# A change to a kernel

A Trainium2 kernel in Tile for eight cores. Each change is traced through the code before it is run; then its result is given, and at the end why.

## The inputs

From the reference program:

~~~python
D_MODEL = 1024
BATCH = 1
SEQ = 512
DEPTH = 2
N_A = DEPTH // 2
N_B = DEPTH - N_A
CONV_WIDTH = 3
N_HEADS = 8
HEAD_DIM = 64
V_DIM = 2 * HEAD_DIM
D_FF = 4 * D_MODEL
Q_BLOCK = 128
EPS = 1e-6
NEG_INF = -1e30
kernel_name = "yoco_shortconv_diffattn_trunk"
_drawn_inputs = setup_float32
def setup_float32(seed: int = 0) -> dict:
    key = jax.random.key(0)
    ks = jax.random.split(key, 24)
    f32 = jnp.float32
    def nrm(k, shape, scale):
        return jax.random.normal(k, shape, f32) * scale
    def gain(k, shape):
        return 1.0 + 0.02 * jax.random.normal(k, shape, f32)
    D = D_MODEL
    return {
        "x": jax.random.normal(ks[0], (BATCH, SEQ, D), f32),
        "a_norm": gain(ks[1], (N_A, D)),
        "a_w_in": nrm(ks[2], (N_A, D, 3 * D), D ** -0.5),
        "a_conv": nrm(ks[3], (N_A, CONV_WIDTH, D), CONV_WIDTH ** -0.5),
        "a_w_out": nrm(ks[4], (N_A, D, D), D ** -0.5),
        "kv_norm": gain(ks[5], (D,)),
        "w_kv": nrm(ks[6], (D, N_HEADS * 2 * HEAD_DIM + N_HEADS * V_DIM), D ** -0.5),
        "k_norm": gain(ks[7], (HEAD_DIM,)),
        "b_norm": gain(ks[8], (N_B, D)),
        "w_q": nrm(ks[9], (N_B, D, N_HEADS * 2 * HEAD_DIM), D ** -0.5),
        "q_norm": gain(ks[10], (N_B, HEAD_DIM)),
        "lam_q1": nrm(ks[11], (N_B, HEAD_DIM), 0.1),
        "lam_k1": nrm(ks[12], (N_B, HEAD_DIM), 0.1),
        "lam_q2": nrm(ks[13], (N_B, HEAD_DIM), 0.1),
        "lam_k2": nrm(ks[14], (N_B, HEAD_DIM), 0.1),
        "sub_norm": gain(ks[15], (N_B, V_DIM)),
        "w_o": nrm(ks[16], (N_B, N_HEADS * V_DIM, D), (N_HEADS * V_DIM) ** -0.5),
        "mlp_norm": gain(ks[17], (DEPTH, D)),
        "w_up": nrm(ks[18], (DEPTH, D, D_FF), D ** -0.5),
        "w_down": nrm(ks[19], (DEPTH, D_FF, D), D_FF ** -0.5),
    }
def setup_float32(seed=0):
    import zlib
    import numpy as np
    out = dict(_drawn_inputs(seed))
    spreads = {}
    factors = {'kv_norm': 6.849,
     'k_norm': 8.0,
     'b_norm': 8.0,
     'q_norm': 8.0,
     'lam_k1': 3.357,
     'lam_q2': 3.85,
     'lam_k2': 5.641,
     'sub_norm': 8.0,
     'mlp_norm': 2.83}
    for name, (base, spread) in spreads.items():
        noise = np.random.default_rng([zlib.crc32(name.encode()), seed]).standard_normal(out[name].shape)
        drawn = base * np.exp(spread * noise) if base else spread * noise
        out[name] = __import__('jax').numpy.asarray(drawn.astype(out[name].dtype))
    for name, factor in factors.items():
        out[name] = (out[name] * factor).astype(out[name].dtype)
    return out
def setup_inputs():
    return {k: jnp.asarray(v).astype(jnp.bfloat16) for k, v in setup_float32(0).items()}
~~~

## The kernel

This version passes the check below. Lines that stand in the diff are not repeated here, as marked.

~~~python
import math
from concourse import mybir
import concourse.bass as bass
ALU = mybir.AluOpType
AF = mybir.ActivationFunctionType
AX = mybir.AxisListType
BF = mybir.dt.bfloat16
F32 = mybir.dt.float32
FP = mybir.dt.float16
ASC = 2.0 ** -8
CORES = ("core_a", "core_b", "hbm")
GROUPS = [list(range(8))]
EPS = 1e-6
LAM_INIT = 0.8 - 0.6 * math.exp(-0.3 * 1)
NEG = -1e30
H = 2
T = 256
D = 1024
def input_shard_spec():
    return {
        "a_w_out": (None, None, CORES),
        "w_q": (None, None, CORES),
        "w_o": (None, None, CORES),
        "w_up": (None, None, CORES),
        "w_down": (None, CORES, None),
    }
def kernel(tc, ins, outs):
    nc = tc.nc
    pid = nc.partition_id()
    V, S, PE, G, SP = nc.vector, nc.scalar, nc.tensor, nc.gpsimd, nc.sync
    with tc.sbuf_pool(name="const", bufs=1) as cp, \
         tc.sbuf_pool(name="wts", bufs=1) as wp, \
         tc.sbuf_pool(name="act", bufs=1) as ap, \
         tc.sbuf_pool(name="tmp", bufs=2) as tp, \
         tc.psum_pool(name="pmm", bufs=4) as pmm, \
         tc.psum_pool(name="ptr", bufs=2) as ptr, \
         tc.psum_pool(name="psm", bufs=2) as psm:
        xr = ap.tile([128, 4, D], BF, name="xr")
        xv = ins["x"][0].rearrange("(b p) f -> p b f", p=128)
        win = wp.tile([128, 8, 3, 128], BF, name="win", tag="win")
# ... lines 41 to 60 stand in the diff
        wdn = [wp.tile([128, 4, D], BF, name=f"wdn{l}") for l in range(2)]
        wqkvf = wp.tile([128, 8, 384], FP, name="wqkvf")
        wo_b = wp.tile([128, 8, 128], BF, name="wo_b")
        def late_rows():
            SP.dma_start(out=rowsB[0:8, :], in_=ins["kv_norm"][:].rearrange("(k p) -> k p", p=128))
            SP.dma_start(out=rowsB[8:16, :], in_=ins["b_norm"][0].rearrange("(k p) -> k p", p=128))
            SP.dma_start(out=rowsB[16:17, :], in_=ins["sub_norm"][:, :])
            for c in range(2):
                SP.dma_start(out=rowsB[17:18, c * 64:(c + 1) * 64], in_=ins["q_norm"][:, :])
                SP.dma_start(out=rowsB[18:19, c * 64:(c + 1) * 64], in_=ins["k_norm"][:].rearrange("(o d) -> o d", o=1))
            for n, nm in enumerate(("lam_q1", "lam_k1", "lam_q2", "lam_k2")):
                SP.dma_start(out=lamr[:, n, :], in_=ins[nm][:, :])
        def gated(out, in_, gate=None):
            if gate is not None:
                first = out[0:1, 0:1, 0:1] if len(out.shape) == 3 else out[0:1, 0:1]
                g1 = gate[0:1, 0:1]
                G.tensor_copy(out=first, in_=g1.unsqueeze(2) if len(out.shape) == 3 else g1)
            SP.dma_start(out=out, in_=in_)
        def load_up(l, cs, gate=None):
            u = kp(ins["w_up"][l])
            for c in cs:
                gated(wup[l][:, 2 * c:2 * c + 2, :], u[:, 2 * c:2 * c + 2, :], gate)
        def load_dn(l, cs, gate=None):
            d = kp(ins["w_down"][l])
            for c in cs:
                gated(wdn[l][:, c, :], d[:, c, :], gate)
        def load_qkv(gate=None):
            wqkv = wp.tile([128, 8, 384], BF, name="wqkv", tag="win")
            gated(wqkv[:, :, 0:128], kp(ins["w_q"][0]), gate)
            gated(wqkv[:, :, 128:256], kp(ins["w_kv"][:, own]), gate)
# ... lines 91 to 123 stand in the diff
                V.tensor_scalar(out=qg[sl, c:c + 1], in0=gainB[sl, 17:18], scalar1=gainB[sl, 18:19], scalar2=0.125,
                                op0=ALU.mult, op1=ALU.mult)
            V.tensor_scalar(out=subg[:], in0=gainB[:, 16:17], scalar1=1.0 - LAM_INIT, scalar2=None, op0=ALU.mult)
            lp = cp.tile([1, 2, 64], F32, name="lp")
            l2 = cp.tile([1, 2], F32, name="l2")
            l3 = cp.tile([1, 1], F32, name="l3")
            V.tensor_tensor(out=lp[:, 0, :], in0=lamr[:, 0, :], in1=lamr[:, 1, :], op=ALU.mult)
            V.tensor_tensor(out=lp[:, 1, :], in0=lamr[:, 2, :], in1=lamr[:, 3, :], op=ALU.mult)
            V.tensor_reduce(out=l2[:], in_=lp[:], axis=AX.X, op=ALU.add)
# ... lines 133 to 141 stand in the diff
                V.tensor_scalar(out=wqkvf[:, k, 128:384], in0=wqkv[:, k, 128:384], scalar1=gainB[:, k:k + 1],
                                scalar2=None, op0=ALU.mult)
        x0T = ap.tile([128, H, T], FP, name="x0T")
        u = ap.tile([128, 2 + H * T], F32, name="u")
        V.memset(u[:, 0:2], 0.0)
        kT = ap.tile([128, H * T], FP, name="kT")
        vt = ap.tile([128, 4, 128], FP, name="vt")
        def per_half(nm, shape, dt):
# ... lines 150 to 156 stand in the diff
        xg = [per_half(f"xg{i}_", [128, T], F32) for i in range(2)]
        gmine, gall = per_half("gmine", [128, T], FP), per_half("gall", [128, 8, T], FP)
        XDT = (FP, FP, BF)
        xm = [per_half(f"xm{i}_", [128, T], XDT[i]) for i in range(3)]
        xa = [per_half(f"xa{i}_", [128, 8, T], XDT[i]) for i in range(3)]
        sm_ = [per_half(f"ssm{i}_", [128, 2], F32) for i in range(3)]
        sa = [per_half(f"ssa{i}_", [128, 8, 2], F32) for i in range(3)]
        res = [per_half("res0_", [128, T], F32), xm[1], per_half("res2_", [128, T], F32)]
        PDT = (FP, BF)
        pm = [per_half("pm0_", [128, 8, T], FP), [None, None]]
        pa = [per_half(f"pa{i}_", [128, 8, T], PDT[i]) for i in range(2)]
        omine, oall = per_half("omine", [128, T], FP), per_half("oall", [128, 8, T], FP)
        fm, fa = per_half("fm", [128, 2, 128], BF), per_half("fa", [128, 2, 8, 128], BF)
        shared = [t for grp in (gall, oall, fa, *xa, *sa, *pa) for t in grp]
        evac_turn = [0]
        def evac(out, in_):
            evac_turn[0] ^= 1
            if evac_turn[0]:
                S.copy(out, in_)
            else:
                V.tensor_copy(out=out, in_=in_)
        nsem = 24
        with tc.collective(replica_groups=GROUPS, shared_outs=[t[:] for t in shared], sems=nsem) as cc:
            sems = list(cc.sems)
            def allgather(dst, src, pat="R p f -> S p R f"):
                s = sems.pop()
                n = cc.remote_dma_broadcast_einops(dst[:], src[:], remote_sem=s, repeat=pat)
                cc.wait_inc(s, n, acquire=[dst[:]])
            def alltoall(dst, src):
                s = sems.pop()
                n = cc.remote_dma_broadcast_einops(dst[:], src[:], remote_sem=s, rearrange="R p S f -> S p R f")
                cc.wait_inc(s, n, acquire=[dst[:]])
            def bcast(col):
                ps = psm.tile([128, 512], F32, name="sps")
                for b in range(2):
# ... lines 192 to 213 stand in the diff
                t = [ptr.tile([128, 1024], FP, name="tps") for _ in range(2)]
                for b in range(2):
                    for k in range(8):
                        o = (k % 4) * T + b * 128
                        PE.transpose(t[k // 4][:, o:o + 128], xns[h][:, b, k * 128:(k + 1) * 128], ident[:])
                return t
            def x_evac(h, t):
# ... lines 221 to 230 stand in the diff
                    PE.transpose(t[:, b * 128:(b + 1) * 128], xns[h][:, b, own], ident[:])
                return t
# ... lines 233 to 243 stand in the diff
            def gate_conv(h, cv, bb):
                vs = tp.tile([128, T], F32, name="vs")
                y = tp.tile([128, T], F32, name="y")
                bs = tp.tile([128, T], F32, name="bs")
# ... lines 248 to 257 stand in the diff
                allgather(gall[h], gmine[h])
            def stats_of(i, h):
                sq = tp.tile([128, T], BF, name="sq")
                S.activation(sq[:], res[i][h][:], AF.Square)
                sp = psm.tile([128, 512], F32, name="sps")
                for b in range(2):
                    PE.matmul(sp[:, b:b + 1], lhsT=sq[:, b * 128:(b + 1) * 128], rhs=onesb[:], start=True, stop=True)
                V.tensor_copy(out=sm_[i][h][:], in_=sp[:, 0:2])
                allgather(sa[i][h], sm_[i][h])
            def ms_of(i, h):
                ms = tp.tile([128, 2], F32, name="ms")
                V.tensor_reduce(out=ms[:], in_=sa[i][h][:].rearrange("p r b -> p b r"), axis=AX.X, op=ALU.add)
                V.scalar_tensor_tensor(out=ms[:], in0=ms[:], scalar=1.0 / D, in1=eph[h][:], op0=ALU.mult, op1=ALU.add)
                return ms
            def out_proj(w, src, res_in, rg, i, h, g):
                ps = psm.tile([128, 512], F32, name="sps")
                for k in range(8):
                    PE.matmul(ps[:, 0:T], lhsT=w[:, k, :], rhs=src[h][:, k, :], start=k == 0, stop=k == 7)
                V.scalar_tensor_tensor(out=xm[i][h][:], in0=ps[:, 0:T], scalar=g, in1=rg[:], op0=ALU.mult, op1=ALU.add)
                allgather(xa[i][h], xm[i][h])
                V.tensor_tensor(out=res[i][h][:], in0=ps[:, 0:T], in1=res_in, op=ALU.add)
            acts = {}
            def up(l, i, h, ms):
                if ms[0] == 0:
                    acts[l, h] = tp.tile([128, 4, T], PDT[l], name=f"a{l}", tag="a")
                a = acts[l, h]
                for m in ms:
                    z = pmm.tile([128, 512], F32, name="mm")
                    for k in range(8):
                        PE.matmul(z[:, 0:T], lhsT=wup[l][:, k, m * 128:(m + 1) * 128], rhs=xa[i][h][:, k, :],
                                  start=k == 0, stop=k == 7)
                    r = tp.tile([128, T], F32, name="relu")
                    S.activation(r[:], z[:, 0:T], AF.Relu, scale=ASC if l == 0 else 1.0)
                    V.tensor_tensor(out=a[:, m, :], in0=z[:, 0:T], in1=r[:], op=ALU.mult)
            def down(l, h, m2s):
                a = acts[l, h]
                if l == 1 and m2s[0] == 0:
                    pm[1][h] = ap.tile([128, 8, T], BF, name=f"pm1_{h}", tag=f"xnT{h}")
                for m2 in m2s:
                    z = pmm.tile([128, 512], F32, name="mm")
                    for mm in range(2):
                        m = 2 * m2 + mm
                        for k in range(4):
                            PE.matmul(z[:, mm * T:(mm + 1) * T], lhsT=wdn[l][:, k, m * 128:(m + 1) * 128],
                                      rhs=a[:, k, :], start=k == 0, stop=k == 3)
                    evac(pm[l][h][:, 2 * m2:2 * m2 + 2, :].rearrange("p m t -> p (m t)"), z[:])
                if m2s[-1] == 3:
                    alltoall(pa[l][h], pm[l][h])
            scales = {}
            def mlp_scale(l, i, h):
                ms = ms_of(i, h)
                V.reciprocal(out=ms[:], in_=ms[:])
                ps = bcast(ms)
                r2 = scales[l, h] = tp.tile([128, T], F32, name="r2")
                V.scalar_tensor_tensor(out=r2[:], in0=ps[:, 0:T], scalar=1.0 / ASC if l == 0 else 1.0, in1=R0[h][:],
                                       op0=ALU.mult, op1=ALU.mult)
            def mlp_sum(l, h):
                ps = psm.tile([128, 512], F32, name="sps")
                for r in range(8):
                    PE.matmul(ps[:, 0:T], lhsT=(ident if l == 0 else identb)[:], rhs=pa[l][h][:, r, :], start=r == 0,
                              stop=r == 7)
                t = tp.tile([128, T], F32, name="t2")
                V.tensor_tensor(out=t[:], in0=ps[:, 0:T], in1=scales[l, h][:], op=ALU.mult)
                return t
            def mlp0_out(h):
# ... lines 323 to 329 stand in the diff
                for k in range(8):
                    PE.matmul(z[:, 0:384], lhsT=xa[1][h][:, k, b * 128:(b + 1) * 128], rhs=wqkvf[:, k, :],
                              start=k == 0, stop=k == 7)
            def a_rx(h):
# ... lines 334 to 388 stand in the diff
                V.tensor_scalar(out=e0[:], in0=s0[:], scalar1=s0[:], scalar2=EPS, op0=ALU.mult, op1=ALU.mult)
            def a_pv(h, b):
                i = 2 * h + b
                n = (i + 1) * 128
                t = ptr.tile([128, 1024], FP, name="tps")
# ... lines 394 to 417 stand in the diff
                xo = tp.tile([128, T], FP, name="xo")
                V.tensor_tensor(out=xo[:], in0=t[:], in1=res[2][h][:], op=ALU.add)
                ft = ptr.tile([128, 1024], FP, name="tps")
                for b in range(2):
                    PE.transpose(ft[:, b * 128:(b + 1) * 128], xo[:, b * 128:(b + 1) * 128], ident[:])
                for b in range(2):
                    S.activation(fm[h][:, b, :], ft[:, b * 128:(b + 1) * 128], AF.Copy, scale=ir0[h][:, b:b + 1])
                allgather(fa[h], fm[h], "R p b f -> S p b R f")
                SP.dma_start(out=outs[0][0, h * T:(h + 1) * T, :].rearrange("(b p) f -> p b f", p=128),
# ... lines 427 to 436 stand in the diff
                S.copy(R0[0][:], rb[:, 0:T])
                load_up(0, (0,), xnT[0][:, 3, :])
                cv = pmm.tile([128, 512], F32, name="mm")
                bb = pmm.tile([128, 512], F32, name="mm")
# ... lines 441 to 446 stand in the diff
                x_own_evac(0, t)
                x_stats(1, False)
                x_scales(0)
                t = x_transpose(1)
                x_evac(1, t)
                rb = bcast(r0[1])
                S.copy(R0[1][:], rb[:, 0:T])
# ... lines 454 to 462 stand in the diff
                load_dn(0, (2, 3), gmine[1])
                stats_of(0, 0)
                x_own_evac(1, t)
# ... lines 466 to 480 stand in the diff
                up(0, 0, 1, (3,))
# ... lines 482 to 526 stand in the diff
                down(1, 0, (0, 1, 2, 3))
                up(1, 2, 1, (0, 1, 2))
                mlp_scale(1, 2, 1)
                finish(0)
                up(1, 2, 1, (3,))
                down(1, 1, (0, 1, 2, 3))
                finish(1)
~~~

## The check

Each version is built for the chip and then run in the instruction-level simulator with its race detector on. The run must end, and the outputs must be finite and agree with the reference within bounds. A version can fail by a data race, a semaphore race, a deadlock, NaN or inf, wrong values, a read of memory that it has not written, or a refusal by the build. The simulator fills memory that was never written with NaN and refuses most reads of bytes that still belong to an earlier tile. Tile gives a tile its slot at its first write; tiles of one tag take their slots in the order in which the code first writes them, while other ready work may be reordered; a deadlock over slots is found when the kernel is built. The race detector takes semaphore waits and drains, with what follows from them, as order. Queue order serves between TensorE's matmuls and transposes, except in the row-tile case below; on another engine it does not order a compute instruction's write after an earlier compute instruction's read, whatever the distance. It also counts as data races, when nothing orders them, two engines on one PSUM bank and 32-partition quadrant, reads included; two matmuls from different row tiles of one tiling mode into one bank and quadrant; and two Pool instructions in which different Q7 cores both read or both write the same 16 partitions, the cores being counted from each operand's start partition. A wait on an engine's compute instruction covers its earlier compute instructions. Most reads of SBUF or PSUM bytes last written under another tensor's name are refused, padding included.

## Change 1, to the kernel above

~~~diff
--- before.py
+++ after.py
@@ -41,20 +41,21 @@
         def kp(src):
             return src.rearrange("(k p) f -> p k f", p=128)
         own = bass.ds(pid * 128, 128)
-        rowsA = cp.tile([16, 128], BF, name="rowsA")
+        rowsN = cp.tile([8, 128], BF, name="rowsN")
+        rowsA = cp.tile([8, 128], BF, name="rowsA")
         rowsB = cp.tile([32, 128], BF, name="rowsB")
         lamr = cp.tile([1, 4, 64], BF, name="lamr")
         V.memset(rowsA[:], 0.0)
         V.memset(rowsB[:], 0.0)
-        S.dma_start(out=rowsA[0:8, :], in_=ins["a_norm"][0].rearrange("(k p) -> k p", p=128))
-        for b in range(2):
+        S.dma_start(out=rowsN[:], in_=ins["a_norm"][0].rearrange("(k p) -> k p", p=128))
+        for b in range(3):
             SP.dma_start(out=xr[:, b, :], in_=xv[:, b, :])
-        SP.dma_start(out=rowsA[8:10, :], in_=ins["mlp_norm"][:, own])
-        SP.dma_start(out=rowsA[10:13, :], in_=ins["a_conv"][0][:, own])
         for j in (1, 2, 0):
             SP.dma_start(out=win[:, :, j, :], in_=kp(ins["a_w_in"][0][:, bass.ds(pid * 128 + j * 1024, 128)]))
-        for b in range(2, 4):
-            SP.dma_start(out=xr[:, b, :], in_=xv[:, b, :])
+            if j == 1:
+                SP.dma_start(out=rowsA[0:2, :], in_=ins["mlp_norm"][:, own])
+                SP.dma_start(out=rowsA[2:5, :], in_=ins["a_conv"][0][:, own])
+        SP.dma_start(out=xr[:, 3, :], in_=xv[:, 3, :])
         wo_a = wp.tile([128, 8, 128], BF, name="wo_a")
         SP.dma_start(out=wo_a[:], in_=kp(ins["a_w_out"][0]))
         wup = [wp.tile([128, 8, 512], BF, name=f"wup{l}") for l in range(2)]
@@ -91,33 +92,36 @@
             gated(wqkv[:, :, 256:384], kp(ins["w_kv"][:, bass.ds(pid * 128 + 1024, 128)]), gate)
             return wqkv
         ident = cp.tile([128, 128], FP, name="ident")
+        identb = cp.tile([128, 128], BF, name="identb")
         identf = cp.tile([128, 128], F32, name="identf")
         maskn = cp.tile([128, 128], BF, name="maskn")
         onesb = cp.tile([128, 1], BF, name="onesb")
         onesr = cp.tile([1, 128], F32, name="onesr")
-        epst = cp.tile([128, 1], F32, name="epst")
-        V.memset(epst[:], EPS)
-        V.memset(onesb[:], 1.0)
-        V.memset(onesr[:], 1.0)
-        V.memset(identf[:], 1.0)
-        G.affine_select(out=identf[:], in_=identf[:], pattern=[[-1, 128]], compare_op=ALU.is_equal, fill=0.0,
-                        base=0, channel_multiplier=1)
-        V.tensor_copy(out=ident[:], in_=identf[:])
-        V.memset(maskn[:], 0.0)
-        G.affine_select(out=maskn[:], in_=maskn[:], pattern=[[-1, 128]], compare_op=ALU.is_ge, fill=NEG,
-                        base=0, channel_multiplier=1)
-        S.preload_act_table_set("natural_log_exp_and_others")
-        identb = cp.tile([128, 128], BF, name="identb")
-        V.tensor_copy(out=identb[:], in_=identf[:])
-        gainA = cp.tile([128, 16], F32, name="gainA")
+        zeros = cp.tile([128, 512], BF, name="zeros")
+        gainN = cp.tile([128, 8], F32, name="gainN")
+        gainA = cp.tile([128, 8], F32, name="gainA")
         gainB = cp.tile([128, 32], F32, name="gainB")
         qg = cp.tile([128, 2], F32, name="qg")
         subg = cp.tile([128, 1], F32, name="subg")
         neglam = cp.tile([128, 1], F32, name="neglam")
-        def late_consts(wqkv):
-            gps = ptr.tile([128, 1024], BF, name="tps")
-            PE.transpose(gps[:, 0:32], rowsB[:], identb[0:32, 0:32])
-            V.tensor_copy(out=gainB[:], in_=gps[:, 0:32])
+        def consts():
+            V.memset(identf[:], 1.0)
+            G.affine_select(out=identf[:], in_=identf[:], pattern=[[-1, 128]], compare_op=ALU.is_equal, fill=0.0,
+                            base=0, channel_multiplier=1)
+            V.memset(zeros[:], 0.0)
+            V.memset(maskn[:], 0.0)
+            V.memset(onesb[:], 1.0)
+            V.memset(onesr[:], 1.0)
+            V.tensor_copy(out=identb[:], in_=identf[:])
+            V.tensor_copy(out=ident[:], in_=identf[:])
+            G.affine_select(out=maskn[:], in_=maskn[:], pattern=[[-1, 128]], compare_op=ALU.is_ge, fill=NEG,
+                            base=0, channel_multiplier=1)
+        def transpose_rows(out, rows, n):
+            gps = psm.tile([128, 1024], BF, name="sps")
+            PE.transpose(gps[:, 0:n], rows[:], identb[0:n, 0:n])
+            S.copy(out[:], gps[:, 0:n])
+        def late_consts():
+            transpose_rows(gainB, rowsB, 32)
             V.memset(qg[:], 0.0)
             for c in range(2):
                 sl = slice(c * 64, (c + 1) * 64)
@@ -133,9 +137,12 @@
             S.activation(l2[:], l2[:], AF.Exp)
             V.tensor_scalar(out=l3[:], in0=l2[:, 1:2], scalar1=l2[:, 0:1], scalar2=-LAM_INIT, op0=ALU.subtract,
                             op1=ALU.add)
+            return l3
+        def late_lam(l3):
             lps = psm.tile([128, 512], F32, name="sps")
             PE.matmul(lps[:, 0:1], lhsT=onesr[:], rhs=l3[:], start=True, stop=True)
             V.tensor_copy(out=neglam[:], in_=lps[:, 0:1])
+        def fold_qkv(wqkv):
             for k in range(8):
                 V.tensor_scalar(out=wqkvf[:, k, 0:128], in0=wqkv[:, k, 0:128], scalar1=gainB[:, 8 + k:9 + k],
                                 scalar2=None, op0=ALU.mult)
@@ -150,7 +157,6 @@
             return [ap.tile(shape, dt, name=f"{nm}{h}") for h in range(H)]
         xnT = [ap.tile([128, 8, T], FP, name=f"xnT{h}", tag=f"xnT{h}") for h in range(H)]
         r0 = per_half("r0_", [128, 2], F32)
-        lr0 = per_half("lr0_", [128, 2], F32)
         ir0 = per_half("ir0_", [128, 2], F32)
         eph = per_half("eph", [128, 2], F32)
         R0 = per_half("R0_", [128, T], F32)
@@ -192,22 +198,22 @@
                     PE.matmul(ps[:, b * 128:(b + 1) * 128], lhsT=col[:, b:b + 1].to_broadcast([128, 128]),
                               rhs=identf[:], start=True, stop=True)
                 return ps
-            lnx = per_half("lnx", [128, 2], F32)
+            ms0 = per_half("ms0_", [128, 2], F32)
             xns = [None, None]
             def x_stats(h, split):
                 xn = xns[h] = tp.tile([128, 2, D], FP, name="xn")
-                ss = tp.tile([128, 2], F32, name="ss0")
                 for b in range(2):
                     junk = tp.tile([128, D], BF, name="junk")
                     xb = xr[:, 2 * h + b, :]
+                    ms = ms0[h][:, b:b + 1]
                     if b and split:
-                        V.scalar_tensor_tensor(out=junk[:], in0=xb, scalar=1.0, in1=xb, op0=ALU.mult, op1=ALU.mult,
-                                               accum_out=ss[:, b:b + 1])
+                        V.scalar_tensor_tensor(out=junk[:], in0=xb, scalar=1.0 / D, in1=xb, op0=ALU.mult, op1=ALU.mult,
+                                               accum_out=ms)
                     else:
-                        S.activation(junk[:], xb, AF.Square, accum_out=ss[:, b:b + 1])
-                for b in range(2):
-                    S.activation(lnx[h][:, b:b + 1], ss[:, b:b + 1], AF.Ln, scale=1.0 / D, bias=epst[:])
-                    S.activation(r0[h][:, b:b + 1], lnx[h][:, b:b + 1], AF.Exp, scale=-0.5)
+                        S.activation(junk[:], xb, AF.Square, scale=1.0 / 32, accum_out=ms)
+                for b in range(2):
+                    G.tensor_scalar(out=r0[h][:, b:b + 1], in0=ms0[h][:, b:b + 1], scalar1=EPS, scalar2=-0.5,
+                                    op0=ALU.add, op1=ALU.pow)
                     V.tensor_scalar(out=xn[:, b, :], in0=xr[:, 2 * h + b, :], scalar1=r0[h][:, b:b + 1], scalar2=None,
                                     op0=ALU.mult)
             def x_transpose(h):
@@ -221,10 +227,10 @@
                 for k in range(8):
                     src = t[k // 4][:, (k % 4) * T:(k % 4 + 1) * T]
                     if k < 4:
-                        V.tensor_scalar(out=xnT[h][:, k, :], in0=src, scalar1=gainA[:, k:k + 1], scalar2=None,
+                        V.tensor_scalar(out=xnT[h][:, k, :], in0=src, scalar1=gainN[:, k:k + 1], scalar2=None,
                                         op0=ALU.mult)
                     else:
-                        S.activation(xnT[h][:, k, :], src, AF.Copy, scale=gainA[:, k:k + 1])
+                        S.activation(xnT[h][:, k, :], src, AF.Copy, scale=gainN[:, k:k + 1])
             def x_own(h):
                 t = ptr.tile([128, 1024], FP, name="tps")
                 for b in range(2):
@@ -233,11 +239,9 @@
             def x_own_evac(h, t):
                 S.copy(x0T[:, h, :], t[:, 0:T])
             def x_scales(h):
-                S.activation(xg[0][h][:], x0T[:, h, :], AF.Copy, scale=gainA[:, 8:9])
-                S.activation(ir0[h][:], lnx[h][:], AF.Exp, scale=0.5)
-                S.activation(eph[h][:], lnx[h][:], AF.Exp, scale=-1.0)
-                G.tensor_scalar(out=lr0[h][:], in0=lnx[h][:], scalar1=-0.5, scalar2=None, op0=ALU.mult)
-                G.tensor_scalar(out=eph[h][:], in0=eph[h][:], scalar1=EPS, scalar2=None, op0=ALU.mult)
+                S.activation(xg[0][h][:], x0T[:, h, :], AF.Copy, scale=gainA[:, 0:1])
+                G.tensor_scalar(out=ir0[h][:], in0=ms0[h][:], scalar1=EPS, scalar2=0.5, op0=ALU.add, op1=ALU.pow)
+                G.tensor_scalar(out=eph[h][:], in0=r0[h][:], scalar1=2.0, scalar2=EPS, op0=ALU.pow, op1=ALU.mult)
             def in_mm(h, o, j):
                 for k in range(8):
                     PE.matmul(o, lhsT=win[:, k, j, :], rhs=xnT[h][:, k, :], start=k == 0, stop=k == 7)
@@ -248,10 +252,10 @@
                 S.copy(vs[:], cv[:, T:2 * T])
                 o = 2 + h * T
                 V.tensor_tensor(out=u[:, o:o + T], in0=cv[:, 0:T], in1=vs[:], op=ALU.mult)
-                V.tensor_scalar(out=y[:], in0=u[:, o:o + T], scalar1=gainA[:, 12:13], scalar2=None, op0=ALU.mult)
-                V.scalar_tensor_tensor(out=y[:], in0=u[:, o - 1:o - 1 + T], scalar=gainA[:, 11:12], in1=y[:],
+                V.tensor_scalar(out=y[:], in0=u[:, o:o + T], scalar1=gainA[:, 4:5], scalar2=None, op0=ALU.mult)
+                V.scalar_tensor_tensor(out=y[:], in0=u[:, o - 1:o - 1 + T], scalar=gainA[:, 3:4], in1=y[:],
                                        op0=ALU.mult, op1=ALU.add)
-                V.scalar_tensor_tensor(out=y[:], in0=u[:, o - 2:o - 2 + T], scalar=gainA[:, 10:11], in1=y[:],
+                V.scalar_tensor_tensor(out=y[:], in0=u[:, o - 2:o - 2 + T], scalar=gainA[:, 2:3], in1=y[:],
                                        op0=ALU.mult, op1=ALU.add)
                 V.tensor_tensor(out=bs[:], in0=bb[:, 0:T], in1=R0[h][:], op=ALU.mult)
                 V.tensor_tensor(out=gmine[h][:], in0=bs[:], in1=y[:], op=ALU.mult)
@@ -323,7 +327,7 @@
                 t = mlp_sum(0, h)
                 V.tensor_tensor(out=xm[1][h][:], in0=t[:], in1=res[0][h][:], op=ALU.add)
                 allgather(xa[1][h], xm[1][h])
-                S.activation(xg[1][h][:], xm[1][h][:], AF.Copy, scale=gainA[:, 9:10])
+                S.activation(xg[1][h][:], xm[1][h][:], AF.Copy, scale=gainA[:, 1:2])
             at = {}
             def a_qkv(h, b):
                 z = at["z", h, b] = pmm.tile([128, 512], F32, name="mm")
@@ -334,55 +338,55 @@
                 ms = ms_of(1, h)
                 rx = at["rx", h] = tp.tile([128, 2], F32, name="rx")
                 ep = at["ep", h] = tp.tile([128, 2], F32, name="ep")
-                S.activation(rx[:], ms[:], AF.Ln)
-                S.activation(rx[:], rx[:], AF.Exp, scale=-0.5)
                 V.tensor_scalar(out=ep[:], in0=ms[:], scalar1=EPS, scalar2=None, op0=ALU.mult)
-            def a_norm1(h, b):
+                G.tensor_scalar(out=rx[:], in0=ms[:], scalar1=-0.5, scalar2=None, op0=ALU.pow)
+            def a_norm(h, b):
                 z = at["z", h, b]
                 sq = tp.tile([128, T], F32, name="sqk")
                 s4 = at["s4", h, b] = tp.tile([128, 4], F32, name="s4")
-                S.activation(sq[:], z[:, 0:256], AF.Square)
+                S.activation(sq[:], z[:, 0:256], AF.Square, scale=0.125)
                 V.tensor_reduce(out=s4[:], in_=sq[:].rearrange("p (g d) -> p g d", g=4), axis=AX.X, op=ALU.add)
-            def a_norm2(h, b):
-                z, s4 = at["z", h, b], at["s4", h, b]
-                V.tensor_scalar(out=s4[:], in0=s4[:], scalar1=1.0 / 64, scalar2=at["ep", h][:, b:b + 1], op0=ALU.mult,
-                                op1=ALU.add)
-                S.activation(s4[:], s4[:], AF.Ln)
-                S.activation(s4[:], s4[:], AF.Exp, scale=-0.5)
-                qkn = tp.tile([128, 4, 64], FP, name="qkn")
-                V.tensor_tensor(out=qkn[:], in0=z[:, 0:256].rearrange("p (g d) -> p g d", g=4),
-                                in1=s4[:].unsqueeze(2).to_broadcast([128, 4, 64]), op=ALU.mult)
+                qr = at["qr", h, b] = tp.tile([128, 128], FP, name="qr")
+                S.copy(qr[:], z[:, 0:128])
+                G.tensor_scalar(out=s4[:], in0=s4[:], scalar1=at["ep", h][:, b:b + 1], scalar2=-0.5, op0=ALU.add,
+                                op1=ALU.pow)
+                kn = at["kn", h, b] = tp.tile([128, 2, 64], FP, name="kn")
+                V.tensor_tensor(out=kn[:], in0=z[:, 128:256].rearrange("p (g d) -> p g d", g=2),
+                                in1=s4[:, 2:4].unsqueeze(2).to_broadcast([128, 2, 64]), op=ALU.mult)
                 S.activation(vt[:, 2 * h + b, :], z[:, 256:384], AF.Copy, scale=at["rx", h][:, b:b + 1])
+            def a_qT(h, b):
                 t = ptr.tile([128, 1024], FP, name="tps")
-                for w in range(2):
-                    PE.transpose(t[:, w * 128:(w + 1) * 128], qkn[:, 2 * w:2 * w + 2, :].rearrange("p g d -> p (g d)"),
-                                 ident[:])
-                i = 2 * h + b
+                PE.transpose(t[:, 0:128], at["qr", h, b][:], ident[:])
                 qT = at["qT", h, b] = tp.tile([128, 2, 128], FP, name="qT")
-                V.tensor_copy(out=kT[:, i * 128:(i + 1) * 128], in_=t[:, 128:256])
                 for c in range(2):
                     V.tensor_scalar(out=qT[:, c, :], in0=t[:, 0:128], scalar1=qg[:, c:c + 1], scalar2=None,
                                     op0=ALU.mult)
+            def a_kT(h, b):
+                i = 2 * h + b
+                t = ptr.tile([128, 1024], FP, name="tps")
+                PE.transpose(t[:, 0:128], at["kn", h, b][:].rearrange("p g d -> p (g d)"), ident[:])
+                V.tensor_copy(out=kT[:, i * 128:(i + 1) * 128], in_=t[:, 0:128])
             def a_score(h, b):
                 i = 2 * h + b
                 n = (i + 1) * 128
+                s4 = at["s4", h, b]
                 for c in range(2):
                     z = pmm.tile([128, 512], F32, name="mm")
                     PE.matmul(z[:, 0:n], lhsT=at["qT", h, b][:, c, :], rhs=kT[:, 0:n], start=True, stop=False)
                     PE.matmul(z[:, i * 128:n], lhsT=identb[:], rhs=maskn[:], start=False, stop=True)
                     m = tp.tile([128, 1], F32, name=f"mx{c}")
                     V.tensor_reduce(out=m[:], in_=z[:, 0:n], axis=AX.X, op=ALU.max, negate=True)
+                    V.tensor_tensor(out=m[:], in0=m[:], in1=s4[:, c:c + 1], op=ALU.mult)
                     p = at["p", h, b, c] = tp.tile([128, 512], FP, name=f"p{c}")
                     s_ = at["s", h, b, c] = tp.tile([128, 1], F32, name=f"s{c}")
-                    S.activation(p[:, 0:n], z[:, 0:n], AF.Exp, bias=m[:], accum_out=s_[:])
+                    S.activation(p[:, 0:n], z[:, 0:n], AF.Exp, bias=m[:], scale=s4[:, c:c + 1], accum_out=s_[:])
             def a_mix(h, b):
                 i = 2 * h + b
                 n = (i + 1) * 128
                 s0, s1 = at["s", h, b, 0], at["s", h, b, 1]
                 nl = tp.tile([128, 1], F32, name="nl")
                 e0 = at["e0", h, b] = tp.tile([128, 1], F32, name="e0")
-                V.reciprocal(out=nl[:], in_=s1[:])
-                V.tensor_scalar(out=nl[:], in0=nl[:], scalar1=s0[:], scalar2=neglam[:], op0=ALU.mult, op1=ALU.mult)
+                V.tensor_scalar(out=nl[:], in0=s0[:], scalar1=s1[:], scalar2=neglam[:], op0=ALU.divide, op1=ALU.mult)
                 aa = at["aa", h, b] = tp.tile([128, 512], FP, name="aa")
                 V.scalar_tensor_tensor(out=aa[:, 0:n], in0=at["p", h, b, 1][:, 0:n], scalar=nl[:],
                                        in1=at["p", h, b, 0][:, 0:n], op0=ALU.mult, op1=ALU.add)
@@ -394,24 +398,22 @@
                 for j in range(i + 1):
                     PE.transpose(t[:, j * 128:(j + 1) * 128], at["aa", h, b][:, j * 128:(j + 1) * 128], ident[:])
                 aT = tp.tile([128, 512], FP, name="aT")
-                S.copy(aT[:, 0:n], t[:, 0:n])
+                V.tensor_copy(out=aT[:, 0:n], in_=t[:, 0:n])
                 o = at["o", h, b] = psm.tile([128, 512], F32, name="sps")
                 for j in range(i + 1):
                     PE.matmul(o[:, 0:128], lhsT=aT[:, j * 128:(j + 1) * 128], rhs=vt[:, j, :], start=j == 0,
                               stop=j == i)
                 junk = tp.tile([128, 128], BF, name="junk2")
                 so = at["so", h, b] = tp.tile([128, 1], F32, name="so")
-                S.activation(junk[:], o[:, 0:128], AF.Square, accum_out=so[:])
+                S.activation(junk[:], o[:, 0:128], AF.Square, scale=128 ** -0.5, accum_out=so[:])
+                G.tensor_scalar(out=so[:], in0=so[:], scalar1=at["e0", h, b][:], scalar2=-0.5, op0=ALU.add,
+                                op1=ALU.pow)
+                on = at["on", h, b] = tp.tile([128, 128], FP, name="on")
+                V.tensor_scalar(out=on[:], in0=o[:, 0:128], scalar1=so[:], scalar2=r0[h][:, b:b + 1], op0=ALU.mult,
+                                op1=ALU.mult)
             def a_out(h, b):
-                o, so = at["o", h, b], at["so", h, b]
-                V.tensor_scalar(out=so[:], in0=so[:], scalar1=1.0 / 128, scalar2=at["e0", h, b][:], op0=ALU.mult,
-                                op1=ALU.add)
-                S.activation(so[:], so[:], AF.Ln)
-                S.activation(so[:], so[:], AF.Exp, scale=-0.5, bias=lr0[h][:, b:b + 1])
-                on = tp.tile([128, 128], FP, name="on")
-                V.tensor_scalar(out=on[:], in0=o[:, 0:128], scalar1=so[:], scalar2=None, op0=ALU.mult)
                 t = ptr.tile([128, 1024], FP, name="tps")
-                PE.transpose(t[:, 0:128], on[:], ident[:])
+                PE.transpose(t[:, 0:128], at["on", h, b][:], ident[:])
                 S.activation(omine[h][:, b * 128:(b + 1) * 128], t[:, 0:128], AF.Copy, scale=subg[:])
             def finish(h):
                 t = mlp_sum(1, h)
@@ -427,10 +429,12 @@
                              in_=fa[h][:].rearrange("p b r f -> p b (r f)"))
             E = mybir.EngineType
             with tc.manual_schedule(engines={E.PE, E.Activation, E.DVE, E.Pool}):
+                consts()
+                warm = pmm.tile([128, 512], F32, name="mm")
+                for _ in range(9):
+                    PE.matmul(warm[:], lhsT=zeros[:, 0:128], rhs=zeros[:], start=True, stop=True)
+                transpose_rows(gainN, rowsN, 8)
                 x_stats(0, True)
-                gps = psm.tile([128, 1024], BF, name="sps")
-                PE.transpose(gps[:, 0:16], rowsA[:], identb[0:16, 0:16])
-                V.tensor_copy(out=gainA[:], in_=gps[:, 0:16])
                 t = x_transpose(0)
                 x_evac(0, t)
                 rb = bcast(r0[0])
@@ -441,6 +445,7 @@
                 in_mm(0, cv[:, 0:T], 1)
                 in_mm(0, cv[:, T:2 * T], 2)
                 t = x_own(0)
+                transpose_rows(gainA, rowsA, 8)
                 in_mm(0, bb[:, 0:T], 0)
                 gate_conv(0, cv, bb)
                 load_up(0, (1, 2, 3), gmine[0])
@@ -454,9 +459,10 @@
                 cv = pmm.tile([128, 512], F32, name="mm")
                 bb = pmm.tile([128, 512], F32, name="mm")
                 in_mm(1, cv[:, 0:T], 1)
+            with tc.manual_schedule(engines={E.PE, E.Pool}):
+                out_proj(wo_a, gall, x0T[:, 0, :], xg[0][0], 0, 0, gainA[:, 0:1])
+                load_dn(0, (0, 1), xm[0][0])
                 in_mm(1, cv[:, T:2 * T], 2)
-                out_proj(wo_a, gall, x0T[:, 0, :], xg[0][0], 0, 0, gainA[:, 8:9])
-                load_dn(0, (0, 1), xm[0][0])
                 t = x_own(1)
                 in_mm(1, bb[:, 0:T], 0)
                 gate_conv(1, cv, bb)
@@ -466,15 +472,17 @@
                 x_scales(1)
                 late_rows()
                 up(0, 0, 0, (0, 1))
-                out_proj(wo_a, gall, x0T[:, 1, :], xg[0][1], 0, 1, gainA[:, 8:9])
+                l3 = late_consts()
+                out_proj(wo_a, gall, x0T[:, 1, :], xg[0][1], 0, 1, gainA[:, 0:1])
                 wqkv = load_qkv(xm[0][1])
                 up(0, 0, 0, (2, 3))
+                late_lam(l3)
                 stats_of(0, 1)
                 mlp_scale(0, 0, 0)
                 down(0, 0, (0, 1, 2, 3))
                 load_up(1, (0, 1), pm[0][0][:, 7, :])
-                late_consts(wqkv)
                 up(0, 0, 1, (0, 1, 2))
+                fold_qkv(wqkv)
                 mlp_scale(0, 0, 1)
                 mlp0_out(0)
                 load_up(1, (2, 3), xm[1][0])
@@ -482,45 +490,49 @@
                 stats_of(1, 0)
                 down(0, 1, (0, 1, 2, 3))
                 gated(wo_b[:], kp(ins["w_o"][0]), pm[0][1][:, 7, :])
+                a_qkv(0, 0)
                 a_rx(0)
-                a_qkv(0, 0)
-                a_norm1(0, 0)
+                a_norm(0, 0)
                 a_qkv(0, 1)
-                a_norm2(0, 0)
-                a_norm1(0, 1)
+                a_qT(0, 0)
+                a_norm(0, 1)
+                a_kT(0, 0)
+                a_qT(0, 1)
                 a_score(0, 0)
-                a_norm2(0, 1)
                 mlp0_out(1)
                 load_dn(1, range(4), xm[1][1])
+                a_kT(0, 1)
+                a_score(0, 1)
                 a_mix(0, 0)
-                a_score(0, 1)
                 a_pv(0, 0)
                 stats_of(1, 1)
                 a_mix(0, 1)
+                a_pv(0, 1)
                 a_out(0, 0)
-                a_pv(0, 1)
-                a_rx(1)
-                a_qkv(1, 0)
-                a_norm1(1, 0)
                 a_out(0, 1)
                 allgather(oall[0], omine[0])
+                a_qkv(1, 0)
+                a_rx(1)
+                a_norm(1, 0)
                 a_qkv(1, 1)
-                a_norm2(1, 0)
-                a_norm1(1, 1)
+                a_qT(1, 0)
+                a_norm(1, 1)
+                a_kT(1, 0)
+                a_qT(1, 1)
                 a_score(1, 0)
-                a_norm2(1, 1)
+                a_kT(1, 1)
+                a_score(1, 1)
+                out_proj(wo_b, oall, res[1][0][:], xg[1][0], 2, 0, gainA[:, 1:2])
                 a_mix(1, 0)
-                a_score(1, 1)
-                out_proj(wo_b, oall, res[1][0][:], xg[1][0], 2, 0, gainA[:, 9:10])
                 a_pv(1, 0)
                 a_mix(1, 1)
+                a_pv(1, 1)
                 stats_of(2, 0)
                 a_out(1, 0)
-                a_pv(1, 1)
                 a_out(1, 1)
                 allgather(oall[1], omine[1])
                 up(1, 2, 0, (0, 1))
-                out_proj(wo_b, oall, res[1][1][:], xg[1][1], 2, 1, gainA[:, 9:10])
+                out_proj(wo_b, oall, res[1][1][:], xg[1][1], 2, 1, gainA[:, 1:2])
                 up(1, 2, 0, (2, 3))
                 stats_of(2, 1)
                 mlp_scale(1, 2, 0)
~~~

### Trace

1. The hunks, in order.
   - Rows: `rowsN` [8,128] is new, `rowsA` shrinks to [8,128], and the input DMAs are reordered.
   - Constants: all fills move into `consts()`. `identb`, `zeros` and `gainN` change place or are new, and `epst` and the table preload go.
   - `transpose_rows` uses the psm tag "sps". `late_consts` is split into `late_consts`, `late_lam` and `fold_qkv`.
   - `lnx` is replaced by `ms0`, and `lr0` goes. `x_stats` and `x_scales` use Pool `pow`.
   - `gainA` columns move from 8..12 to 0..4.
   - Attention: `a_norm`, `a_qT` and `a_kT` replace `a_norm1/2`. `s4` goes into the Exp scale, `nl` uses divide, and `on` moves into `a_pv`.
   - Schedule: nine warm matmuls (tag "mm"), a second `manual_schedule` with PE and Pool only, and a new order.

2. Rows. `rowsN[:]` is filled by one DMA of 8 rows before its transpose. `rowsA` is memset in full, then rows 0:2 (mlp_norm) and 2:5 (conv) are loaded, and rows 5..7 are zero. Old column 8 becomes 0, 9 becomes 1, and 10..12 become 2..4. `x_evac` reads `gainN[:, k:k + 1]`. `gate_conv` reads 4:5, 3:4, 2:3. The `xg` reads are 0:1 and 1:2, and all four `out_proj` calls use 0:1 or 1:2. No old index remains. xr blocks 0, 1, 2, then 3 are all loaded.

3. `transpose_rows`: the input is [n,128] bf16 and the output is `gps[:, 0:n]` bf16, with n = 8, 8, 32. The PSUM page of the Trainium skill says a 2-byte transpose writes pairs in whole words; n is even and the step is one, so each element lands at its own address. `identb[0:n,0:n]` is written in `consts()`, which is called first. `gainN` is made before `x_evac(0, t)`, and `gainA` before `gate_conv(0, ...)` and `x_scales(0)`. Closed.

4. Warm matmuls: `zeros` is memset, and each output is 512 fp32, one bank. Nine start=True writes go to one bank, all from K=128, so no second row tile appears. Queue order serves. Nothing reads the tile, so its release hangs only on the matmuls. The tiles after it are cv, bb, cv, bb; the fifth "mm" tile takes warm's slot. Closed.

5. Statistics. Square with scale 1/32 sums x²/1024. The Vector form gives x·(1/1024)·x. Both are the mean. `r0 = (ms+EPS)^-0.5`, `ir0 = (ms+EPS)^0.5`, and `eph = r0²·EPS`, equal to the old EPS·exp(-lnx). Are the Pool operands legal? `ms0`, `r0`, `ms`, `s4`, `so`, `ep` and `e0` are all SBUF tiles, so the PSUM ban is not touched. `eph` reads `r0` that Pool wrote: every operand starts at partition 0, so each Q7 core reads what it wrote, and Tile tracks the dependency. The Trainium skill does not say whether Pool takes `pow`; this stays a small open risk.

6. Attention algebra. Square with 0.125 sums z²/64, then `ep` is added and the power -0.5 taken: the old s4. `kn` carries columns 2:4. The query stays raw in `qr`, and `s4[:, c:c+1]` is applied in the Exp as scale. `m` is -max(z)·s4, and s4 is positive, so exp(s4·z + m) is the old softmax. The mask -1e30 times s4 stays hugely negative and finite, and its exponential is 0.
   Does raw q overflow fp16? The residual is near 10 in normalised units, since relu² of spread 2.83 gives roughly that through `w_down`. With the b_norm factor 8, q is near 80. `qg` is about 8·8·0.125 = 8, so `qT` is near 640 and a few thousand at most, below 65504. Scores are fp32. Closed.

7. Output algebra. `nl = s0 / s1 * neglam` equals the old form; the two pointer scalars are both F32. Square with 128^-0.5 gives the mean of o², `e0` is added, and the power is -0.5. `on = o·so·r0` replaces the old exponent bias `lr0` = ln r0. Equal.

8. Definition before use in the new order. `a_qkv(0,0)` precedes `a_rx(0)`, but only `a_norm` reads `rx` and `ep`. `a_score(0,0)` reads kT 0:128 after `a_kT(0,0)`. `a_score(0,1)` reads 0:256 after `a_kT(0,1)`. `a_score(1,0)` reads 0:384 and `a_score(1,1)` 0:512, each after its own `a_kT`. `qg` comes from `late_consts`, `neglam` from `late_lam` before the first `a_mix`, and `wqkvf` from `fold_qkv` before `a_qkv(0,0)`. `wqkv` shares tag "win"; its first write follows the last `in_mm(1, bb...)` in the code. Closed.

9. Slots, since Vector and Scalar are now freely scheduled in the second block. Does a tile's last access ever come after the first write of the tile two later in its tag?
   - `s4(0,0)` ends at `a_score(0,0)`; `s4(1,0)` begins later. The `p`, `s`, `qT`, `aa` and `e0` tags keep at most two alive.
   - `on(0,0)` and `on(0,1)` live until their `a_out`, both before `a_pv(1,0)`.
   - "sps": `o` now ends inside `a_pv`.
   - "tps": `x_own(1)` holds one until `x_own_evac(1, t)`, with no other "tps" between.
   - "mm": cv and bb of half 1 are two; `out_proj` between uses "sps".
   Code order is therefore a valid schedule, and no cycle appears.

10. PSUM sharing. z of `a_qkv` is read by Scalar (Square, `qr`, `vt`) and Vector (`kn`); o is read by Scalar, then Vector through `so`. Tile serialises a same-bank pair of engines within one tensor. Transposes into "tps" are read by Vector alone in `a_qT` and `a_kT`. Closed.

11. Space per partition.
    - wts: 6144+2048+16384+16384+6144+2048 = 49152.
    - act: about 111624, plus about 500 of small tiles.
    - tmp: 22016 of large tiles and about 70 small, twice, near 44170.
    - const: about 4830, with `zeros` 1024.
    The sum is near 210270 bytes. The usable 208 KiB in the SBUF page is 212992. Padding small tiles to 32 bytes adds about 1400, leaving about 1.3 KiB. The growth is about 1.2 KiB, since `qr` and `kn` equal the removed `qkn`. It fits, narrowly.

12. Removed preload: Exp, Square, Relu and Copy remain. The ScalarE page of the Trainium skill says a back-end pass puts a load before every activation that needs one. Correctness does not hang on the preload line.

13. Semaphores: the number of `allgather` and `alltoall` calls is unchanged against `nsem = 24`, and every core runs the same order. Pool's program order places each `pow` after producers that come earlier in the code, so no cross-engine cycle forms.

14. Weighing. No certain fault was found. The residual risks are a build refusal (Pool `pow`, or the narrow SBUF margin), then an unforeseen slot cycle in the part with free Vector and Scalar order. The riskiest new access is `scale=s4[:, c:c + 1]` in `a_score`, two stages after its write. It is closed by `s4 = at["s4", h, b]` with two slots and no third `s4` before that read. The forecast is that the version passes.

Verdict before the run: it passes the check (chance of passing: 77 in 100).

### Result

The version was refused by the build.

~~~text
AssertionError: tensor_scalar on nc.gpsimd: op0=add and op1=pow must each be one of bypass, add, subtract, mult, max, min, is_equal, is_gt, is_ge, is_le, is_lt, the Pool engine's TENSOR_SCALAR op set (neuron-cc: NCC_IXCG966 "Instruction engine check failed (Pool)"; a bit-vector op pair is a Vector-engine-only form there, NCC_IBIR766). not_equal and the bit-vector ops run on nc.vector.tensor_scalar; divide, pow, mod and abs_max on neither engine's tensor_scalar
~~~

## Trying a fix

Steps 5 and 14 left Pool `pow` open; the message's `op0=add`, `op1=pow` fit the first call, `r0` in `x_stats`. The other five `pow` uses, and Vector's `divide` in `a_mix`, which step 7 accepted, fall under the same rule. Ln/Exp, products and `V.reciprocal` supply them; the preload serves Ln.

~~~diff
--- before.py
+++ after.py
@@ -105,4 +105,8 @@
         subg = cp.tile([128, 1], F32, name="subg")
         neglam = cp.tile([128, 1], F32, name="neglam")
+        S.preload_act_table_set("natural_log_exp_and_others")
+        def power(out, in_, e):
+            S.activation(out, in_, AF.Ln)
+            S.activation(out, out, AF.Exp, scale=e)
         def consts():
             V.memset(identf[:], 1.0)
@@ -213,6 +217,7 @@
                         S.activation(junk[:], xb, AF.Square, scale=1.0 / 32, accum_out=ms)
                 for b in range(2):
-                    G.tensor_scalar(out=r0[h][:, b:b + 1], in0=ms0[h][:, b:b + 1], scalar1=EPS, scalar2=-0.5,
-                                    op0=ALU.add, op1=ALU.pow)
+                    G.tensor_scalar(out=ms0[h][:, b:b + 1], in0=ms0[h][:, b:b + 1], scalar1=EPS, scalar2=None,
+                                    op0=ALU.add)
+                    power(r0[h][:, b:b + 1], ms0[h][:, b:b + 1], -0.5)
                     V.tensor_scalar(out=xn[:, b, :], in0=xr[:, 2 * h + b, :], scalar1=r0[h][:, b:b + 1], scalar2=None,
                                     op0=ALU.mult)
@@ -241,6 +246,6 @@
             def x_scales(h):
                 S.activation(xg[0][h][:], x0T[:, h, :], AF.Copy, scale=gainA[:, 0:1])
-                G.tensor_scalar(out=ir0[h][:], in0=ms0[h][:], scalar1=EPS, scalar2=0.5, op0=ALU.add, op1=ALU.pow)
-                G.tensor_scalar(out=eph[h][:], in0=r0[h][:], scalar1=2.0, scalar2=EPS, op0=ALU.pow, op1=ALU.mult)
+                power(ir0[h][:], ms0[h][:], 0.5)
+                V.scalar_tensor_tensor(out=eph[h][:], in0=r0[h][:], scalar=EPS, in1=r0[h][:], op0=ALU.mult, op1=ALU.mult)
             def in_mm(h, o, j):
                 for k in range(8):
@@ -340,5 +345,5 @@
                 ep = at["ep", h] = tp.tile([128, 2], F32, name="ep")
                 V.tensor_scalar(out=ep[:], in0=ms[:], scalar1=EPS, scalar2=None, op0=ALU.mult)
-                G.tensor_scalar(out=rx[:], in0=ms[:], scalar1=-0.5, scalar2=None, op0=ALU.pow)
+                power(rx[:], ms[:], -0.5)
             def a_norm(h, b):
                 z = at["z", h, b]
@@ -349,6 +354,6 @@
                 qr = at["qr", h, b] = tp.tile([128, 128], FP, name="qr")
                 S.copy(qr[:], z[:, 0:128])
-                G.tensor_scalar(out=s4[:], in0=s4[:], scalar1=at["ep", h][:, b:b + 1], scalar2=-0.5, op0=ALU.add,
-                                op1=ALU.pow)
+                V.tensor_scalar(out=s4[:], in0=s4[:], scalar1=at["ep", h][:, b:b + 1], scalar2=None, op0=ALU.add)
+                power(s4[:], s4[:], -0.5)
                 kn = at["kn", h, b] = tp.tile([128, 2, 64], FP, name="kn")
                 V.tensor_tensor(out=kn[:], in0=z[:, 128:256].rearrange("p (g d) -> p g d", g=2),
@@ -387,5 +392,6 @@
                 nl = tp.tile([128, 1], F32, name="nl")
                 e0 = at["e0", h, b] = tp.tile([128, 1], F32, name="e0")
-                V.tensor_scalar(out=nl[:], in0=s0[:], scalar1=s1[:], scalar2=neglam[:], op0=ALU.divide, op1=ALU.mult)
+                V.reciprocal(out=nl[:], in_=s1[:])
+                V.tensor_scalar(out=nl[:], in0=nl[:], scalar1=s0[:], scalar2=neglam[:], op0=ALU.mult, op1=ALU.mult)
                 aa = at["aa", h, b] = tp.tile([128, 512], FP, name="aa")
                 V.scalar_tensor_tensor(out=aa[:, 0:n], in0=at["p", h, b, 1][:, 0:n], scalar=nl[:],
@@ -407,6 +413,6 @@
                 so = at["so", h, b] = tp.tile([128, 1], F32, name="so")
                 S.activation(junk[:], o[:, 0:128], AF.Square, scale=128 ** -0.5, accum_out=so[:])
-                G.tensor_scalar(out=so[:], in0=so[:], scalar1=at["e0", h, b][:], scalar2=-0.5, op0=ALU.add,
-                                op1=ALU.pow)
+                V.tensor_scalar(out=so[:], in0=so[:], scalar1=at["e0", h, b][:], scalar2=None, op0=ALU.add)
+                power(so[:], so[:], -0.5)
                 on = at["on", h, b] = tp.tile([128, 128], FP, name="on")
                 V.tensor_scalar(out=on[:], in0=o[:, 0:128], scalar1=so[:], scalar2=r0[h][:, b:b + 1], op0=ALU.mult,
~~~

No `pow` or `divide` stays at a printed place, and every replacement uses a form that the passing kernel already used or an operation the message allows. `ms0` now holds the mean plus EPS, which both of its readers want. No tile is added, so the space total stands. What weighs against a pass is a second fault that the refusal hid: the narrow SBUF margin, or a slot cycle where Vector and Scalar are freely ordered. Chance of passing: 74 in 100.

The patched version passed the check.

The run confirms that no refused operation is left and that the order and the SBUF total hold; it was not run on a chip. The patch cures the fault for the check. It gives up Pool's `pow`, the fused forms and the single divide: the powers return to Scalar, and the `eph`, `s4` and `so` arithmetic goes to Vector. The preload was not tested alone, so its need is unproven. No printed place is left to mend.

## Why change 1 failed

The deciding rule comes from the build's message: an operation must belong to the set of `tensor_scalar` on the engine that issues it, and an operation outside it ends the build whatever its operands are. Before the change, Pool's printed `tensor_scalar` calls only multiplied, the powers were `AF.Ln` followed by `AF.Exp` on Scalar, and `nl` used `V.reciprocal` and two multiplies.

On a chip. The build refuses this version, so no program exists and nothing reaches a chip.

The trace in hindsight. Step 5 went wrong. It asked "Are the Pool operands legal?", answered with where the tiles lie, and called `pow` itself "a small open risk". That was the deciding question, and step 14 listed it first among the residual risks but still forecast a pass. Step 7 passed `divide` by algebra and never asked whether the Vector engine takes it.

The printed code gave a caution, though no list: no printed line of the passing kernel used `pow` or `divide`. The change put `pow` at six Pool calls, so a refusal anywhere would end the build.

Step 11 is not at fault: `qr` and `kn` together take 512 bytes a slot, the same as `qkn`, as it says. The patched version keeps that layout, adds no tile and was built.

To carry over. When a change moves arithmetic to another engine or brings in a new ALU operation such as `pow` or `divide`, check that operation against the set its instruction takes on that engine, apart from the operands' memory. An operation no passing line uses there is a main risk to weigh.
